# A change to a kernel

A Trainium2 kernel in raw Bass. Each change is traced through the code before it is run; then its result is given, and at the end why.

## The inputs

From the reference program:

~~~python
D_MODEL = 1024
BATCH = 1
SEQ = 512
DEPTH = 1
D_MIX = D_MODEL
ATTN_HEADS = 8
HEAD_DIM = 64
D_ATTN = ATTN_HEADS * HEAD_DIM
CONV_GROUPS = 8
D_CONV = D_MIX - D_ATTN
CONV_WIDTH = 3
IDX_HEADS = 8
IDX_DIM = 64
MAX_TOPK = 256
Q_BLOCK = 128
PEER_HEADS = 8
PEER_KEYS = 128
PEER_EXPERTS = PEER_KEYS * PEER_KEYS
PEER_HALF = 128
PEER_QDIM = 2 * PEER_HALF
PEER_TOPK = 16
EPS = 1e-6
SPLITS = [D_ATTN, D_ATTN, D_ATTN, D_CONV, D_CONV, D_CONV, IDX_HEADS * IDX_DIM, IDX_DIM, IDX_HEADS]
D_IN = sum(SPLITS)
CHUNK = 64
A_HEADS = 8
A_HEAD_DIM = 64
A_WIDTH = A_HEADS * A_HEAD_DIM
A_LEFT_CHUNKS = 8
A_BAND = (A_LEFT_CHUNKS + 1) * CHUNK
A_REL_CLIP = 256
A_N_REL = (CHUNK - 1) + A_REL_CLIP + 1
B_HEADS = 4
B_HEAD_DIM = 128
B_WIDTH = B_HEADS * B_HEAD_DIM
B_CONV = 4
C_WINDOWS = (2, 4, 8, 16)
C_GROUPS = 4
C_GROUP_DIM = 128
C_WIDTH = C_GROUPS * C_GROUP_DIM
N_BRANCH = 3
D_IN_2 = 3 * A_WIDTH + 4 * B_WIDTH + 2 * B_HEADS + C_WIDTH + N_BRANCH * D_MODEL
MOE_GROUPS = 4
def setup_inputs(seed=0):
    out = dict(first_inputs(seed))
    for name, value in second_inputs(seed + 1).items():
        if name != "x":
            out[name + "_2"] = value
    for name, value in third_inputs(seed + 2).items():
        if name != "x":
            out[name + "_3"] = value
    return out
def setup_inputs(seed=0):
    import zlib
    import numpy as np
    out = dict(_drawn_inputs(seed))
    spreads = {}
    factors = {'q_norm_w': 4.012,
     'k_norm_w': 4.426,
     'conv_b': 3.709,
     'gdn_dt_bias_2': 5.288,
     'norm_gain_3': 8.0,
     'w_in_3': 5.509,
     'b_forget_3': 8.0,
     'fox_qk_gain_3': 8.0,
     'moba_qk_gain_3': 8.0,
     'swa_qk_gain_3': 8.0,
     'sinks_3': 64.0,
     'w_out_3': 5.464,
     'rel_bias_3': 8.0}
    for name, (base, spread) in spreads.items():
        noise = np.random.default_rng([zlib.crc32(name.encode()), seed]).standard_normal(out[name].shape)
        drawn = base * np.exp(spread * noise) if base else spread * noise
        out[name] = __import__('jax').numpy.asarray(drawn.astype(out[name].dtype))
    for name, factor in factors.items():
        out[name] = (out[name] * factor).astype(out[name].dtype)
    return out
~~~

## The kernel

This version passes the check below. Parts that the changes do not touch are left out, as marked.

~~~python
import math
from contextlib import ExitStack
import numpy as np
import concourse.bass as bass
from concourse import mybir
ALU = mybir.AluOpType
ACT = mybir.ActivationFunctionType
AX = mybir.AxisListType.X
F32 = mybir.dt.float32
U32 = mybir.dt.uint32
I32 = mybir.dt.int32
F32R = mybir.dt.float32r
P = 128
L = 512
NT = L // P
D = 1024
KD = D // P
# ... lines 18 to 34 left out
    def sem(self, name):
        s = self.nc.alloc_semaphore(f"{self.tag}_{name}")
        self.sems.append(s)
        return s
# ... lines 39 to 45 left out
        self.eng, self.sem, self.n = eng, sem, 0
# ... lines 47 to 55 left out
def tile(t):
    return slice(t * P, (t + 1) * P)
# ... lines 58 to 80 left out
    return st.sb(name + "_high", shape, F32R), st.sb(name + "_low", shape, F32R)
HEADS, HD = 8, 64
DA = HEADS * HD
# ... lines 84 to 99 stand in the diff
        v = st.sb("v", [P, 2, PT])
        ix = st.sb("ix", [P, 2, PT], U32)
        ixf = st.sb("ixf", [P, 2, PT])
        combo = st.sb("combo", [P, PT * PT])
        ts = st.sb("ts", [P, 2, PT])
        pos = st.sb("pos", [P, PT], U32)
        part = st.sb("part", [P, 2, PT], U32)
        partf = st.sb("partf", [P, 2, PT])
        pick = st.sb("pick", [P, 2, PT, PT])
        ef = st.sb("ef", [P, 2, PT])
        shift = st.sb("shift", [P, 2, PT])
        z = st.sb("z", [P, 1])
        uv = st.sb("uv", [P, R, 2, D])
        act_in = st.sb("act_in", [P, 2, PT])
# ... lines 114 to 120 stand in the diff
        uv_in = [st.sem(f"uv_in{i}") for i in range(R)]
        dotted, gelued, softened, weighed = st.sem("dotted"), st.sem("gelued"), st.sem("softened"), st.sem("weighed")
# ... lines 123 to 140 stand in the diff
            def _(pool):
                for g in range(G):
                    pool.wait_ge(chosen, g + 1)
                    for n in range(g * PT, (g + 1) * PT):
                        side, i = of_head(n)
                        if n >= R:
                            pool.wait_ge(added, n - R + 1)
                        pool.indirect_dma_start(uv[:, n % R, :, :].rearrange("p a d -> p (a d)"), None, A["peer_uv"],
                                                bass.IndirectOffsetOnAxis(ap=experts[:, side, i:i + 1], axis=0))\
# ... lines 150 to 168 stand in the diff
                        mm = nc.tensor.matmul(banks[h % 4][:, tile(j)], pqT[:, 2 * h + j, tile(0)], skT[:, 2 * h + j, :],
                                              start=True, stop=True)
                    mm.then_inc(scored, 1)
                def later_scores(t):
                    for b in range(4):
                        pe.wait_ge(moved, b + 5 if t == 1 else PH + 4 * (t - 2) + b + 1)
                        for j in range(4):
                            mm = nc.tensor.matmul(banks[b][:, tile(j)], pqT[:, 4 * b + j, tile(t)],
                                                  skT[:, 4 * b + j, :], start=True, stop=True)
                        mm.then_inc(scored, 1)
                def add_row(n):
                    t, m = place(n)
                    pe.wait_ge(diagonal, n + 1)
                    pe.wait_ge(uv_in[n % R], 16 * (n // R + 1))
                    for j in range(2):
# ... lines 184 to 202 stand in the diff
                        later_scores(1)
                for t in range(1, NT):
                    if t >= 2:
# ... lines 206 to 211 left out
            def _(act):
                def scores(t):
                    if t >= 2:
                        act.wait_ge(used, PH * (t - 1))
                    for b in range(4):
                        act.wait_ge(scored, PH + 4 * (t - 1) + b + 1)
                        nc.scalar.activation(s[:, t % 2, 4 * b:4 * b + 4, :], banks[b][:, :]
                                             .rearrange("p (j k) -> p j k", j=4), ACT.Copy).then_inc(moved, 1)
                def exponentials(g):
# ... lines 221 to 264 stand in the diff
                    if h == 5 and 1 <= t < NT - 1:
                        scores(t + 1)
            @block.vector
            def _(dve):
# ... lines 269 to 284 left out
                def keys(g):
                    t, h = divmod(g, PH)
                    dve.wait_ge(moved, PH + 4 * (t - 1) + h // 2 + 1 if t else h + 1)
                    yield from top16([(s[:, t % 2, 2 * h + a, :], v[:, a, :], ix[:, a, :]) for a in range(2)])
                    chain.step(nc.vector.tensor_copy(ixf[:, :, :], ix[:, :, :]))
                    nc.vector.tensor_tensor(combo[:, :].rearrange("p (i j) -> p i j", i=PT),
                                            v[:, 0, :].unsqueeze(2).broadcast_to([P, PT, PT]),
                                            v[:, 1, :].unsqueeze(1).broadcast_to([P, PT, PT]),
# ... lines 293 to 301 left out
                    for a in range(2):
                        chain.step(nc.vector.tensor_tensor(
                            pick[:, a], partf[:, a, :].unsqueeze(2).broadcast_to([P, PT, PT]),
                            C["iota16"].unsqueeze(1).broadcast_to([P, PT, PT]), ALU.is_equal))
                        yield
                    chain.join()
                    for a in range(2):
                        chain.step(nc.vector.tensor_tensor(
                            pick[:, a], pick[:, a], ixf[:, a, :].unsqueeze(1).broadcast_to([P, PT, PT]), ALU.mult))
# ... lines 311 to 314 left out
                    chain(nc.vector.scalar_tensor_tensor(ef[:, 0], ef[:, 0], float(PK), ef[:, 1], ALU.mult, ALU.add))
# ... lines 316 to 323 left out
                def softmax(g):
                    dve.wait_ge(exped, g + 1)
                    chain(nc.vector.reduce_sum(z[:, 0:1], shift[:, g % 2, :], AX))
                    chain(nc.vector.reciprocal(z[:, :], z[:, :]))
                    nc.vector.tensor_scalar(weights[:, g % 2, :], shift[:, g % 2, :], z[:, 0:1], None, ALU.mult)\
# ... lines 329 to 336 stand in the diff
                def dot(n):
                    t, m = place(n)
                    side, i = of_head(n)
                    dve.wait_ge(uv_in[n % R], 16 * (n // R + 1))
                    nc.vector.tensor_tensor_reduce(uv[:, n % R, 0, :], uv[:, n % R, 0, :], h2[:, t, :], 1.0, 0.0,
                                                   ALU.mult, ALU.add, act_in[:, side, i:i + 1]).then_inc(dotted, 1)
                def collect(t):
                    dve.wait_ge(added, (t + 1) * E)
                    for j in range(2):
                        nc.vector.tensor_copy(out[:, t, j * BANK:(j + 1) * BANK], acc[t % 2][j][:, :])\
# ... lines 347 to 352 left out
                def finish(steps):
                    for _ in steps:
                        pass
                finish(keys(0))
                for g in range(G):
                    t, h = divmod(g, PH)
                    coming = keys(g + 1) if g + 1 < G else iter(())
                    for i in range(PT):
                        n = g * PT + i
# ... lines 362 to 369 stand in the diff
                    if h == 2 and t:
                        collect(t - 1)
                    if t == NT - 1 and 3 <= h < 3 + NT - 1:
                        if h == 3:
# ... lines 374 to 380 stand in the diff
                    chain.step(nc.vector.tensor_tensor(out[:, NT - 1, side], acc[(NT - 1) % 2][j][:, :], gate_row[:, side], ALU.mult))
                chain.join()
                chain(nc.vector.tensor_tensor(x[:, NT - 1, :], x[:, NT - 1, :], out[:, NT - 1, :], ALU.add))
def first_mixer(nc, A, C, x, gate2):
    W = A["w_in"]
    KB = 1024
    with Stage(nc, "firsts") as st:
        arena = Arena(nc, st, 175 * KB)
# ... lines 389 to 396 left out
        h2 = arena.at(0, "h2", [P, NT, D])
        mod = arena.at(16 * KB, "mod", [P, 4, D])
        RAW = 3
        raw = arena.at(32 * KB, "raw", [P, RAW, 1024])
# ... lines 401 to 405 left out
        h2T = arena.at(72 * KB, "h2T", [P, KD, L])
# ... lines 407 to 432 left out
        pieces, starts, ends, now = [], [], [], 0.0
# ... lines 434 to 445 left out
        big, mid, spare, side = ([st.ps(f"{n}{i}") for i in range(2)] for n in ("acc", "mid", "spare", "side"))
# ... lines 447 to 449 left out
        high_done, low_done, bank_done = st.sem("w_high"), st.sem("w_low"), st.sem("bank_done")
        part_used, out_done = st.sem("part_used"), st.sem("out_done")
# ... lines 452 to 460 left out
        def wait_used(eng, p):
# ... lines 462 to 466 left out
            else:
                eng.wait_ge(out_done, 4)
# ... lines 469 to 489 left out
        def loads(sp_queue):
            yield -500.0
            sp_queue.dma_start(c_col[:, :], A["c_col"]).then_inc(c_in, 16)
            for n in range(8):
# ... lines 494 to 496 left out
                if n == 0:
                    sp_queue.dma_start(norm_row[:, :], A["norm1_w"].broadcast_to([P, D])).then_inc(rows_in, 16)
                    sp_queue.dma_start(mod1[:, :, :], A["b_ada"][:, 0:2 * D].rearrange("o (a n) -> o a n", a=2)
                                       .broadcast_to([P, 2, D])).then_inc(rows_in, 16)
                if 1 <= n <= 4:
                    sp_queue.dma_start(x[:, n - 1, :], A["x"][tile(n - 1), :]).then_inc(x_in[n - 1], 16)
            sp_queue.dma_start(C["all"], A["consts"]).then_inc(consts_in, 16)
            yield -60.0
            for dst, name in ((cw[:, :, :], "conv_w_col"), (cb[:, :], "conv_b_col"), (cgain[:, :], "conv_norm_col"),
                              (again[:, :], "attn_norm_col"), (qk_gain[:, :], "qk_norm_cols")):
                sp_queue.dma_start(dst, A[name]).then_inc(small_in, 16)
            for i, r in enumerate((2, 4, 3, 5)):
                sp_queue.dma_start(mod[:, i, :], A["b_ada"][:, r * D:(r + 1) * D].broadcast_to([P, D])).then_inc(mod_in, 16)
            yield 20.0
            sp_queue.wait_ge(rows_normed, NT)
            sp_queue.dma_start(norm_row[:, :], A["norm2_w"].broadcast_to([P, D])).then_inc(norm2_in, 16)
        def ada_in(sp_queue):
            for q in range(8 * (N_ADA - 4)):
                yield ada_key(q - 2) + 1.0
                if q >= 2:
                    sp_queue.wait_ge(ada_used, q - 1)
                j, k = 4 + q // 8, q % 8
                sp_queue.dma_start(ada_raw[:, q % 2, :], A["w_ada"][tile(k), column(j)]).then_inc(ada2_in[q % 2], 16)
            yield ada_key(8 * (N_ADA - 4)) + 8.0
            sp_queue.wait_ge(ada_out, N_ADA)
            sp_queue.dma_start(gate2, mod[0:1, 3, :]).then_inc(gate2_out, 16)
        def ada_tensor(pe):
# ... lines 524 to 534 left out
            for j in range(4, N_ADA):
# ... lines 536 to 542 left out
                nc.tensor.matmul(side[j % 2][:, :], C["ones"], ada_acc(j), start=True, stop=True).then_inc(ada_done, 1)
# ... lines 544 to 637 left out
        def weights_in(sp_queue):
            for p, piece in enumerate(pieces):
                yield -90.0 if p < RAW else starts[p - RAW] + 0.3 if p < HALF1 else split_key(p - RAW) + 2.0
                if p >= RAW:
                    sp_queue.wait_ge(low_done, p - RAW + 1)
                dst = raw[:, p % RAW, 0:piece["kb"] * piece["w"]].rearrange("p (k n) -> p k n", k=piece["kb"])
                sp_queue.dma_start(dst, piece["src"].rearrange("(k p) n -> p k n", p=P)).then_inc(loaded[p % RAW], 16)
# ... lines 645 to 653 left out
        def rounded(act):
            for p, piece in enumerate(pieces):
# ... lines 656 to 669 left out
                nc.scalar.activation(parts_of(p)[0], raw[:, p % RAW, 0:size], ACT.Copy).then_inc(high_done, 1)
        def rests(dve):
            for p, piece in enumerate(pieces):
# ... lines 673 to 676 left out
                nc.vector.tensor_tensor(wl, raw[:, p % RAW, 0:size], wh.bitcast(F32), ALU.subtract).then_inc(low_done, 1)
        def products(pe):
            for p, piece in enumerate(pieces[:HALF1]):
                name, m = piece["group"]
                yield starts[p]
                pe.wait_ge(low_done, p + 1)
# ... lines 683 to 686 left out
                if name == "out":
# ... lines 688 to 693 left out
                    for t in range(NT):
# ... lines 695 to 702 left out
                        if m == 3:
                            mm.then_inc(out_done, 1)
# ... lines 705 to 717 left out
            for t in range(NT):
                yield starts[HALF1] + 5.6 * t
                if t == 0:
                    pe.wait_ge(y_rooted, NT)
                    pe.wait_ge(scaled, n_works)
                    pe.wait_ge(low_done, len(pieces))
# ... lines 724 to 732 left out
                mm.then_inc(out_done, 1)
# ... lines 734 to 738 left out
        use = {g: i for i, g in enumerate(users)}
# ... lines 740 to 901 left out
        at = done_key("k", 3) + 19.0
# ... lines 903 to 1105 left out
        def spare_vector(dve):
# ... lines 1107 to 1113 left out
            for key, _, what, i in sorted(later):
# ... lines 1115 to 1141 left out
                else:
                    dve.wait_ge(y_normed, i + 1)
                    for b in range(4):
                        dve.wait_ge(y_high, 4 * i + b + 1)
                        nc.vector.scalar_tensor_tensor(yT[1][:, b, tile(i)], yr[:, b, tile(i)], again[:, b:b + 1],
                                                       yT[0][:, b, tile(i)].bitcast(F32), ALU.mult, ALU.subtract)\
# ... lines 1148 to 1153 stand in the diff
            return ends[HALF1 - 1] - 4.2 + 1.4 * t + 0.2
        def half1_key(t):
            return starts[HALF1] + 5.6 * (t + 1)
        def closed_vector(dve):
# ... lines 1158 to 1162 left out
            for key, what, t in sorted(later):
                yield key
                if what < 2:
                    n = NT * what + t
                    part = slice(BANK * what, BANK * what + BANK)
                    dve.wait_ge(out_done, n + 1)
# ... lines 1169 to 1178 left out
                elif what == 3:
# ... lines 1180 to 1184 left out
                    nc.vector.tensor_tensor(h2[:, t, :], h2[:, t, :], mod[:, 2, :], ALU.add).then_inc(h2_ready, 1)
                else:
                    dve.wait_ge(h2_turned, t + 1)
                    nc.vector.tensor_copy(h2T[turned_part(NT - 1, 1)], four(half0_banks[t % 4])).then_inc(h2_last, 1)
        def closed_scalar(act):
# ... lines 1190 to 1195 left out
            for key, what, t in sorted(later):
# ... lines 1197 to 1208 left out
                else:
# ... lines 1210 to 1212 left out
                    nc.scalar.activation(h2T[turned_part(t, half)], four(half0_banks[n % 4]), ACT.Copy).then_inc(h2_moved, 1)
        def closed_tensor(pe):
            for n in range(2 * NT):
# ... lines 1216 to 1220 left out
                for b in range(4):
                    tr = nc.tensor.transpose(half0_banks[n % 4][:, tile(b)], h2[:, t, tile(4 * half + b)], C["ident"])
                tr.then_inc(h2_turned, 1)
        with nc.Block(no_gpsimd_drain=True) as block:
            @block.sync
# ... lines 1226 to 1231 stand in the diff
                      closed_tensor(pe))
            @block.scalar
            def _(act):
                weave(rows_scalar(act), rounded(act), emptied_by_scalar(act), conv_scalar(act), spare_scalar(act),
                      rel_scalar(act), soft_scalar(act), closed_scalar(act))
            @block.vector
            def _(dve):
                weave(ada_vector(dve), rows_vector(dve), rests(dve), conv_vector(dve), spare_vector(dve), rel_vector(dve),
# ... lines 1240 to 1257 stand in the diff
BW = BH * BD
WINDOWS = (2, 4, 8, 16)
PADW = max(WINDOWS)
GROUPS, PER_GROUP = 4, 8
NE = GROUPS * PER_GROUP
FF = 512
# ... lines 1264 to 1292 left out
    at = np.clip(distances(), -(CH - 1), A_CLIP) + CH - 1
# ... lines 1294 to 1307 left out
        A[n] = row(I[n + "_2"])
# ... lines 1309 to 1314 left out
        self.nc, self.tag, self.base = nc, st.tag, -(-nc.sbuf_base // 32) * 32
        st.sb("arena", [P, size // 4])
    def at(self, offset, name, shape, dt=F32):
        return self.nc.alloc_sbuf_tensor_at(f"{self.tag}_{name}", list(shape), dt, offset=self.base + offset)
# ... lines 1319 to 1334 left out
def mixers(nc, A, C, x):
    W = A["w_in_2"]
    KB = 1024
    with Stage(nc, "mixers") as st:
# ... lines 1339 to 1345 left out
        arena = Arena(nc, st, 175 * KB)
        xT = (arena.at(0, "xT_high", [P, KD, L], F32R), arena.at(16 * KB, "xT_low", [P, KD, L], F32R))
        yT_parts = (arena.at(0, "yT_high", [P, KD, L], F32R), arena.at(16 * KB, "yT_low", [P, KD, L], F32R))
        RAW = 3
        raw = arena.at(32 * KB, "raw", [P, RAW, 1024])
        high, low = (arena.at((44 + 8 * i) * KB, n, [P, 2, 1024], F32R) for i, n in enumerate(("high", "low")))
        at, qkv = 60 * KB, []
# ... lines 1353 to 1360 left out
        k_tm, v_tm, qkT, wT, uu, dec, Lm, QK, T, TT, Lx0, Lx1, kb, vb, S = work.values()
# ... lines 1362 to 1370 left out
        gate = {2: arena.at(late, "gate2", [P, KD, L]), 0: arena.at(late + 24 * KB, "gate0", [P, KD, L]),
# ... lines 1372 to 1386 left out
        pieces, starts, now = [], [], 0.0
# ... lines 1388 to 1429 left out
        high_done, low_done, bank_done = st.sem("w_high"), st.sem("w_low"), st.sem("bank_done")
# ... lines 1431 to 1433 left out
        gated = {n: st.sem(f"gate{n}_ready") for n in (0, 1, 2)}
# ... lines 1435 to 1443 left out
        part_used, out_done, closed = st.sem("part_used"), st.sem("out_done"), st.sem("closed")
# ... lines 1445 to 1463 left out
        def wait_used(eng, p):
# ... lines 1465 to 1469 left out
            else:
                eng.wait_ge(out_done, 4 * (i // 4) + 4)
        def wait_multiplied(eng, name, m):
            eng.wait_ge(bank_done, number[name, m] + 1)
        def weights_in(sp):
            for p, piece in enumerate(pieces):
                yield -100.0 if p < RAW else starts[max(0, p - RAW - 1)] + 0.3
                if p >= RAW:
                    sp.wait_ge(low_done, p - RAW + 1)
                dst = raw[:, p % RAW, 0:piece["kb"] * piece["w"]].rearrange("p (k n) -> p k n", k=piece["kb"])
                sp.dma_start(dst, piece["src"].rearrange("(k p) n -> p k n", p=P)).then_inc(loaded[p % RAW], 16)
        def products(pe):
            ready = {"o2": (pooled_low, 4), "o0": (band_low, 4), "o1": (delta_low, BH)}
            for p, piece in enumerate(pieces):
# ... lines 1484 to 1486 left out
                pe.wait_ge(low_done, p + 1)
# ... lines 1488 to 1490 left out
                for i, (name, m) in enumerate(piece["groups"]):
                    n = number[name, m]
                    if name == "out":
                        half, kp = divmod(m, 4)
                        pe.wait_ge(y_low, 2 * kp + 2)
                        for t in range(NT):
# ... lines 1497 to 1502 left out
                            if kp == 3:
                                mm.then_inc(out_done, 1)
# ... lines 1505 to 1537 left out
        def rounded(act):
            for p, piece in enumerate(pieces):
# ... lines 1540 to 1544 left out
                nc.scalar.activation(high[:, p % 2, 0:size], raw[:, p % RAW, 0:size], ACT.Copy).then_inc(high_done, 1)
        def rests(dve):
            for p, piece in enumerate(pieces):
# ... lines 1548 to 1550 left out
                nc.vector.tensor_tensor(low[:, p % 2, 0:size], raw[:, p % RAW, 0:size],
                                        high[:, p % 2, 0:size].bitcast(F32), ALU.subtract).then_inc(low_done, 1)
# ... lines 1553 to 1589 left out
        def gates_opened(act):
            for i in (2, 0, 1):
# ... lines 1592 to 1595 left out
                for part in range(2):
                    yield group_key[number[f"gate{i}", 4 * part + 3]] + 0.15
                    wait_emptied(act, f"gate{i}", 4 * part + 3)
# ... lines 1599 to 1636 left out
        def rows_closed(dve):
            for n in range(2 * NT):
                half, t = divmod(n, NT)
                yield group_key[number["out", 4 * half + 3]] - 4.0 + 1.5 * t
                dve.wait_ge(out_done, n + 1)
# ... lines 1642 to 1988 left out
        PE_STEPS, LV = 18, len(LEVELS) - 1
# ... lines 1990 to 2082 left out
        def delta_scalar(act, s):
            d, hs = stream_sems[s], slice(SH * s, SH * s + SH)
# ... lines 2085 to 2087 left out
            for t in range(NT):
                base = PE_STEPS * t
                yield hop(s, t, 1)
                act.wait_ge(d["pe"], base + 1)
# ... lines 2092 to 2094 left out
                act.wait_ge(d["pe"], base + 2)
# ... lines 2096 to 2100 left out
                act.wait_ge(d["pe"], base + 3)
                nc.scalar.activation(qkT[:, hs, :], half_bank(two), ACT.Copy).then_inc(d["qkT"], 1)
                for j in range(LV):
                    yield hop(s, t, 10 + 4 * j)
                    act.wait_ge(d["pe"], base + 4 + 2 * j)
                    nc.scalar.activation(X[:, hs, :], half_bank(two), ACT.Copy).then_inc(d["x"], 1)
                yield hop(s, t, 30)
                act.wait_ge(d["pe"], base + 14)
                nc.scalar.activation(wT[:, hs, :], half_bank(two), ACT.Copy).then_inc(d["wT"], 1)
                for c in range(2):
                    half = slice(CH * c, CH * c + CH)
                    yield hop(s, t, 34 + 4 * c)
                    act.wait_ge(d["pe"], base + 16 + 2 * c)
# ... lines 2114 to 2126 left out
        def delta_vector(dve, s):
            d, heads, hs = stream_sems[s], range(SH * s, SH * s + SH), slice(SH * s, SH * s + SH)
# ... lines 2129 to 2138 left out
            for t in range(NT):
                base = PE_STEPS * t
# ... lines 2141 to 2165 left out
                dve.wait_ge(d["pe"], base + 3)
# ... lines 2167 to 2181 left out
                for j in range(LV):
                    yield hop(s, t, 12 + 4 * j)
                    dve.wait_ge(d["pe"], base + 5 + 2 * j)
# ... lines 2185 to 2197 left out
                dve.wait_ge(d["pe"], base + 14)
                nc.vector.tensor_copy(uu[:, hs, :], half_bank(one)).then_inc(d["uu"], 1)
                dve.wait_ge(d["uu"], t + 1)
                for c in range(2):
                    half = slice(CH * c, CH * c + CH)
                    yield hop(s, t, 32 + 4 * c)
                    dve.wait_ge(d["pe"], base + 15 + 2 * c)
# ... lines 2205 to 2210 left out
                    dve.wait_ge(d["pe"], base + 16 + 2 * c)
# ... lines 2212 to 2267 left out
def routing(nc, A, C, x, st, f, rows):
    NL = GROUPS + NE
    raw, xg, ob, banks, wts, over, rows_in, rows_out, w_slot = (f[n] for n in ("raw", "xg", "ob", "banks", "wts", "over", "rows_in",
# ... lines 2271 to 2273 left out
    w_raw, w_high, w_low = st.sb("w_raw", [P, KD, NL]), st.sb("rw_high", [P, KD, NL], F32R), st.sb("rw_low", [P, KD, NL], F32R)
# ... lines 2275 to 2279 left out
    hits, before, pos, count = (st.sb(n, s) for n, s in (("hits", [P, NT, NE]), ("before", [P, NT, NE]), ("pos", [P, NT, NE]),
                                                         ("count", [P, NE])))
    at, most, facts = st.sb("at", [P, 2, NT]), st.sb("most", [P, 1]), st.sb("facts", [P, 2, NT, 4])
    filled, at_slot = (b.rearrange("p (c n) -> p c n", c=2 * NT) for b in (ob[:, 0, :], squares[:, :]))
    rows_loaded, router_loaded, last_loaded, x_stored, slots_made = (
        st.sem(n) for n in ("rows_loaded", "router_loaded", "last_loaded", "x_stored", "slots_made"))
    meaned, mean_ready, varied, rooted, x_ready, turned, x_high, x_low = (
        st.sem(n) for n in ("r_meaned", "r_mean_ready", "r_varied", "r_rooted", "r_x_ready", "r_turned", "r_x_high", "r_x_low"))
    eps_set, w_rounded, w_rest, routed, copied, lg_turned, cleared = (
        st.sem(n) for n in ("eps_set", "rw_rounded", "rw_rest", "routed", "routed_copied", "lg_turned", "xg_zeroed"))
# ... lines 2290 to 2356 left out
    def router_scalar(act):
        yield 9.5
        act.wait_ge(router_loaded, 32)
        nc.scalar.activation(w_high[:, :, :], w_raw[:, :, :], ACT.Copy).then_inc(w_rounded, 1)
# ... lines 2361 to 2390 left out
    def router_vector(dve):
# ... lines 2392 to 2399 left out
        nc.vector.tensor_tensor(w_low[:, :, :], w_raw[:, :, :], w_high[:, :, :].bitcast(F32), ALU.subtract).then_inc(w_rest, 1)
# ... lines 2401 to 2479 left out
    with nc.Block(no_gpsimd_drain=True) as block:
        @block.sync
        def _(sp):
            sp.dma_start(ob[:, 0, :], A["ln1_g"].broadcast_to([P, D])).then_inc(rows_loaded, 16)
            sp.dma_start(ob[:, 1, :], A["ln1_b"].broadcast_to([P, D])).then_inc(rows_loaded, 16)
            sp.dma_start(w_raw[:, :, :], A["router_w"].rearrange("(k p) n -> p k n", p=P)).then_inc(router_loaded, 16)
# ... lines 2486 to 2513 left out
def slotted_experts(nc, A, C, x, wts, over, rows):
    FB, HP, RAW, RING, XG = FF // P, KD // 2, 6, 3, 4
# ... lines 2516 to 2518 left out
    pieces = []
# ... lines 2520 to 2530 left out
    with Stage(nc, "slotted") as st:
        rows_in, rows_out, w_slot = st.sb("rows_in", [P, NE], U32), st.sb("rows_out", [P, NE], U32), st.sb("w_slot", [P, NE])
        raw = st.sb("raw", [P, RAW, HP * FF])
# ... lines 2534 to 2544 left out
        high_done, low_done, used = st.sem("w_high"), st.sem("w_low"), st.sem("w_used")
# ... lines 2546 to 2555 left out
        routing(nc, A, C, x, st, dict(raw=raw, xg=xg, ob=ob, high=high, low=low, wts=wts, over=over, rows_in=rows_in,
                                      rows_out=rows_out, w_slot=w_slot, x_rows=x_rows, results=results, scattered=scattered,
                                      weights_in=weights_in, RAW=RAW, act_h=act_h, banks=(*ps_x, *ps_h, ps_t, *ps_o, spare_bank)), rows)
        with nc.Block(no_gpsimd_drain=True) as block:
            @block.sync
            def _(sp):
                for p in range(RAW, len(pieces)):
                    sp.wait_ge(low_done, p - RAW + 1)
# ... lines 2564 to 2857 left out
GH = GW // HD
# ... lines 2859 to 2880 left out
WIN_AT = [P * t * (t + 1) // 2 for t in range(NT)]
ROWS_AT = 163 * 1024
def last_rows(nc):
    base = -(-nc.sbuf_base // 32) * 32
    return nc.alloc_sbuf_tensor_at("last_rows", [P, 3, D], F32, offset=base + ROWS_AT)
def third_block(nc, A, C, x, out, results, rows):
    W = A["w_in_3"]
    KB = 1024
    with Stage(nc, "third") as st:
        arena = Arena(nc, st, 175 * KB)
# ... lines 2891 to 2898 left out
        RAW = 3
        raw = arena.at(32 * KB, "raw", [P, RAW, 1024])
# ... lines 2901 to 2906 left out
        bias, gate = arena.at(132 * KB, "bias", [P, GH, WIN_AT[-1] + L]), arena.at(132 * KB, "gate", [P, KD, L])
        probs = arena.at(152 * KB, "probs", [P, 2, L])
        squares = arena.at(152 * KB, "squares", [P, D])
        lg, sp = arena.at(156 * KB, "lg", [P, 2, L]), arena.at(160 * KB, "sp", [P, 2, L])
# ... lines 2911 to 2930 left out
        pieces, starts, ends, now = [], [], [], 0.0
# ... lines 2932 to 2943 left out
        big, mid, spare, sb_bank = ([st.ps(f"{n}{i}") for i in range(2)] for n in ("acc", "mid", "spare", "stick"))
        out_banks = (*sb_bank, *mid, *spare, *big)
        loaded = [st.sem(f"w_loaded{i}") for i in range(RAW)]
        high_done, low_done, bank_done = st.sem("w_high"), st.sem("w_low"), st.sem("bank_done")
        part_used, out_done, closed, stored = st.sem("part_used"), st.sem("out_done"), st.sem("closed"), st.sem("stored")
# ... lines 2949 to 3138 left out
        use = {g: i for i, g in enumerate(users)}
# ... lines 3140 to 3215 left out
        at = done_key("ff", 0) + 23.0
# ... lines 3217 to 3649 left out
    I = {k: np.asarray(v) for k, v in I.items()}
    A = {"consts": np.concatenate(list(CONSTS.values()), axis=1)}
# ... lines 3652 to 3671 left out
def program(nc, A, out, blocks=(1, 2, 3)):
# ... lines 3673 to 3676 left out
        C = {name: consts[:, a:a + w] for name, (a, w) in CONST_AT.items()}
# ... lines 3678 to 3686 left out
def columns(v):
# ... lines 3688 to 3696 left out
    A = {n: nc.dram_tensor("in_" + n, a.shape, mybir.dt.from_np(a.dtype), kind="ExternalInput").ap()
         for n, a in arrays.items()}
# ... lines 3699 to 3702 left out
~~~

## The check

Each version is built for the chip and then run in the instruction-level simulator with its race detector on. The run must end, and the outputs must be finite and agree with the reference within bounds. A version can fail by a data race, a semaphore race, a deadlock, NaN or inf, wrong values, a read of memory that it has not written, or a refusal by the build. The simulator fills memory that was never written with NaN and refuses most reads of bytes that still belong to an earlier tile.

## Change 1, to the kernel above

~~~diff
--- before.py
+++ after.py
@@ -84,16 +84,19 @@
 TOPK = 128
 PH, PK, PT = 8, 128, 16
 TAKEN = -3e38
-def retrieval(nc, A, C, arena, h2, h2T, out, x, gate):
+def retrieval(nc, A, C, arena, h2, h2T, out, x, gate, w_first, skT):
     E, R, G, FEW = PH * PT, 10, NT * PH, 4
     N = G * PT
-    KB, NQ, AHEAD = 1024, 2 * PH, 10
-    pqT, skT = arena.at(16 * KB, "pqT", [P, NQ, L]), arena.at(48 * KB, "skT", [P, NQ, PK])
+    KB, NQ, AHEAD = 1024, 2 * PH, 6
+    pqT = arena.at(16 * KB, "pqT", [P, NQ, L])
     s = arena.at(56 * KB, "s", [P, 2, NQ, PK])
     gate_row = arena.at(16 * KB, "gate_row", [P, D])
     w_raw = arena.at(64 * KB, "w_raw", [P, 2, KD, P])
-    woven = {0: (10,), 1: (11,), 2: (12,), 3: (13,), 4: (14, 15)}
-    scores_after = {1: 5, 3: 6, 4: 7}
+    woven = {h: (AHEAD + 2 * h, AHEAD + 2 * h + 1) for h in range((NQ - AHEAD) // 2)}
+    scores_after = {h: AHEAD // 2 + h for h in woven}
+    firsts = [q * FEW for q in range(N // FEW - 1)] + [N - 4, N - 2, N - 1]
+    group_of = {n: q for q, n in enumerate(firsts)}
+    counts = [b - a for a, b in zip(firsts, firsts[1:] + [N])]
     with Stage(nc, "peer") as st:
         experts = st.sb("experts", [P, 2, PT], U32)
         weights = st.sb("weights", [P, 2, PT])
@@ -114,7 +117,8 @@
         diag = st.sb("diag", [P, 4, P])
         banks = [st.ps(f"s{i}") for i in range(4)]
         acc = [[st.ps(f"acc{i}{j}") for j in range(2)] for i in range(2)]
-        w_in, sk_in, multiplied, q_moved = [st.sem(f"wq_in{i}") for i in range(2)], st.sem("sk_in"), st.sem("multiplied"), st.sem("q_moved")
+        w_in, multiplied, q_moved = [st.sem(f"wq_in{i}") for i in range(4)], st.sem("multiplied"), st.sem("q_moved")
+        near_done, near_moved = st.sem("near_done"), st.sem("near_moved")
         scored, moved = st.sem("scored"), st.sem("scores_moved")
         shifted, exped, used, done = st.sem("shifted"), st.sem("exponentials"), st.sem("scores_used"), st.sem("chain")
         chosen = st.sem("experts_chosen")
@@ -123,18 +127,22 @@
         diagonal, added, stored, gate_in = st.sem("diagonal"), st.sem("added"), st.sem("stored"), st.sem("gate_in")
         def place(n):
             return n // E, n % E
+        def place_of(m):
+            return m % 4 if m < 12 else 2 + m % 2
+        def query_weights(m):
+            return w_raw[:, m % 2] if place_of(m) >= 2 else w_first[m % 2]
         def of_head(n):
             return n // PT % 2, n % PT
         with nc.Block(no_gpsimd_drain=True) as block:
             @block.sync
             def _(sp):
-                for m in range(NQ):
-                    if m >= 2:
+                for m in range(2, NQ):
+                    if m >= 12:
                         sp.wait_ge(multiplied, m - 1)
-                    sp.dma_start(w_raw[:, m % 2], A["peer_wq"][:, tile(m)].rearrange("(k p) n -> p k n", p=P))\
-                        .then_inc(w_in[m % 2], 16)
-                    if m == 1:
-                        sp.dma_start(skT[:, :, :], A["subkeys_T"]).then_inc(sk_in, 16)
+                    elif m >= 4:
+                        sp.wait_ge(multiplied, m - 3)
+                    sp.dma_start(query_weights(m), A["peer_wq"][:, tile(m)].rearrange("(k p) n -> p k n", p=P))\
+                        .then_inc(w_in[place_of(m)], 16)
                 sp.wait_ge(scored, PH + 4 * (NT - 1))
                 sp.dma_start(gate_row[:, :], gate.broadcast_to([P, D])).then_inc(gate_in, 16)
             @block.gpsimd
@@ -150,19 +158,26 @@
                             .then_inc(uv_in[n % R], 16)
             @block.tensor
             def _(pe):
+                def near_product(m):
+                    for k in range(KD):
+                        mm = nc.tensor.matmul(acc[0][m][:, 0:P], w_first[m][:, k, :], h2T[:, k, 0:P], start=(k == 0),
+                                              stop=(k == KD - 1))
+                    mm.then_inc(near_done, 1)
                 def product(m, k):
-                    if k == 0:
-                        pe.wait_ge(w_in[m % 2], 16 * (m // 2 + 1))
-                        if m >= 2:
-                            pe.wait_ge(q_moved, m - 1)
-                    mm = nc.tensor.matmul(acc[1][m % 2][:, :], w_raw[:, m % 2, k, :], h2T[:, k, :], start=(k == 0),
-                                          stop=(k == KD - 1))
+                    columns = slice(P, L) if m < 2 else slice(0, L)
+                    if k == 0 and m >= 2:
+                        rounds = sum(place_of(i) == place_of(m) for i in range(2, m + 1))
+                        pe.wait_ge(w_in[place_of(m)], 16 * rounds)
+                        pe.wait_ge(q_moved, m - 1)
+                    mm = nc.tensor.matmul(acc[1][m % 2][:, columns], query_weights(m)[:, k, :], h2T[:, k, columns],
+                                          start=(k == 0), stop=(k == KD - 1))
                     if k == KD - 1:
                         mm.then_inc(multiplied, 1)
                 def first_scores(h):
-                    pe.wait_ge(q_moved, 2 * h + 2)
                     if h == 0:
-                        pe.wait_ge(sk_in, 16)
+                        pe.wait_ge(near_moved, 2)
+                    else:
+                        pe.wait_ge(q_moved, 2 * h + 2)
                     if h >= 4:
                         pe.wait_ge(moved, h - 3)
                     for j in range(2):
@@ -184,19 +199,20 @@
                         mm = nc.tensor.matmul(acc[t % 2][j][:, :], diag[:, n % 4, :], uv[:, n % R, 1, j * BANK:(j + 1) * BANK],
                                               start=(m == 0), stop=(m == E - 1))
                     mm.then_inc(added, 1)
+                near_product(0)
+                near_product(1)
                 for m in range(AHEAD):
                     for k in range(KD):
                         product(m, k)
-                    if m >= 2 and m % 2 == 0:
-                        first_scores(m // 2 - 1)
-                first_scores(AHEAD // 2 - 1)
+                    if m == 0:
+                        first_scores(0)
+                    if m >= 3 and m % 2 == 1:
+                        first_scores(m // 2)
                 for h in range(PH):
-                    steps = [(m, k) for m in woven.get(h, ()) for k in range(KD)]
-                    per = len(steps) // KD
                     for i in range(PT):
                         add_row(h * PT + i)
-                        for step in steps[i * per:(i + 1) * per]:
-                            product(*step)
+                        if h in woven:
+                            product(woven[h][i // KD], i % KD)
                     if h in scores_after:
                         first_scores(scores_after[h])
                     if h == 5:
@@ -221,44 +237,50 @@
                     act.wait_ge(shifted, g + 1)
                     nc.scalar.activation(shift[:, g % 2, :], shift[:, g % 2, :], ACT.Exp).then_inc(exped, 1)
                 def gelu(q):
-                    side, i = of_head(q * FEW)
-                    act.wait_ge(dotted, (q + 1) * FEW)
-                    nc.scalar.activation(act_in[:, side, i:i + FEW], act_in[:, side, i:i + FEW], ACT.Gelu_apprx_tanh)\
+                    side, i = of_head(firsts[q])
+                    few = slice(i, i + counts[q])
+                    act.wait_ge(dotted, firsts[q] + counts[q])
+                    nc.scalar.activation(act_in[:, side, few], act_in[:, side, few], ACT.Gelu_apprx_tanh)\
                       .then_inc(gelued, 1)
                 def diagonals(q):
                     act.wait_ge(weighed, q + 1)
-                    for n in range(q * FEW, (q + 1) * FEW):
+                    for n in range(firsts[q], firsts[q] + counts[q]):
                         side, i = of_head(n)
                         if n >= 4:
                             act.wait_ge(added, n - 3)
                         nc.scalar.activation(diag[:, n % 4, :], C["ident"], ACT.Copy, scale=weights[:, side, i:i + 1])\
                           .then_inc(diagonal, 1)
+                def near_copied(m):
+                    act.wait_ge(near_done, m + 1)
+                    nc.scalar.activation(pqT[:, m, 0:P], acc[0][m][:, 0:P], ACT.Copy).then_inc(near_moved, 1)
                 def query_moved(m):
+                    columns = slice(P, L) if m < 2 else slice(0, L)
                     act.wait_ge(multiplied, m + 1)
-                    nc.scalar.activation(pqT[:, m, :], acc[1][m % 2][:, :], ACT.Copy).then_inc(q_moved, 1)
+                    nc.scalar.activation(pqT[:, m, columns], acc[1][m % 2][:, columns], ACT.Copy).then_inc(q_moved, 1)
                 def first_scores(h):
                     act.wait_ge(scored, h + 1)
                     nc.scalar.activation(s[:, 0, 2 * h:2 * h + 2, :], banks[h % 4][:, 0:2 * PK].rearrange("p (j k) -> p j k", j=2),
                                          ACT.Copy).then_inc(moved, 1)
+                near_copied(0)
+                near_copied(1)
+                first_scores(0)
                 for m in range(AHEAD):
                     query_moved(m)
                     if m >= 3 and m % 2 == 1:
-                        first_scores(m // 2 - 1)
-                    if m == 4:
+                        first_scores(m // 2)
+                    if m == 3:
                         exponentials(0)
-                first_scores(AHEAD // 2 - 1)
                 for g in range(G):
                     t, h = divmod(g, PH)
-                    for i in range(PT // FEW):
-                        q = g * (PT // FEW) + i
+                    mine = [q for q, n in enumerate(firsts) if n // PT == g]
+                    for i, q in enumerate(mine):
                         gelu(q)
                         diagonals(q)
                         if i == 2 and g + 1 < G:
                             exponentials(g + 1)
-                        if i == 2 and g < PH:
-                            for m in woven.get(g, ()):
-                                query_moved(m)
-                    if g < PH and g in scores_after:
+                        if i >= 2 and g in woven:
+                            query_moved(woven[g][i - 2])
+                    if g in scores_after:
                         first_scores(scores_after[g])
                     if g == 5:
                         scores(1)
@@ -329,8 +351,8 @@
                       .then_inc(softened, 1)
                     dve.wait_ge(softened, g + 1)
                 def weigh(q):
-                    side, i = of_head(q * FEW)
-                    few = slice(i, i + FEW)
+                    side, i = of_head(firsts[q])
+                    few = slice(i, i + counts[q])
                     dve.wait_ge(gelued, q + 1)
                     nc.vector.tensor_tensor(weights[:, side, few], weights[:, side, few], act_in[:, side, few],
                                             ALU.mult).then_inc(weighed, 1)
@@ -362,8 +384,8 @@
                         dot(n)
                         if i == 1:
                             softmax(g)
-                        if n >= FEW and i % FEW == 0:
-                            weigh(n // FEW - 1)
+                        if n and n in group_of:
+                            weigh(group_of[n] - 1)
                         for _ in range(3):
                             next(coming, None)
                     finish(coming)
@@ -374,7 +396,7 @@
                             dve.wait_ge(gate_in, 16)
                             dve.wait_ge(stored, 2 * (NT - 1))
                         finish(opened(h - 3))
-                weigh(N // FEW - 1)
+                weigh(len(firsts) - 1)
                 dve.wait_ge(added, N)
                 for j in range(2):
                     side = slice(j * BANK, (j + 1) * BANK)
@@ -1148,6 +1170,7 @@
                           .then_inc(y_low, 1)
         gated, closed, half_squared, whole, rooted2, h2_ready = (st.sem(n) for n in ("gated", "closed", "half_squared", "whole",
                                                                                      "rooted2", "h2_ready"))
+        query_in, subkeys = st.sem("query_in"), arena.at(48 * KB, "subkeys", [P, 2 * PH, PK])
         h2_chain, h2_turned, h2_moved, h2_last = (st.sem(n) for n in ("h2_chain", "h2_turned", "h2_moved", "h2_last"))
         og = temp
         def half0_key(t):
@@ -1226,6 +1249,13 @@
             def _(sp_queue):
                 weave(loads(sp_queue), weights_in(sp_queue), ada_in(sp_queue))
                 sp_queue.wait_ge(gate2_out, 16)
+                sp_queue.wait_ge(low_done, len(pieces))
+                for m in range(2):
+                    sp_queue.dma_start(raw[:, m, :].rearrange("p (k n) -> p k n", k=KD),
+                                       A["peer_wq"][:, tile(m)].rearrange("(k p) n -> p k n", p=P)).then_inc(query_in, 16)
+                sp_queue.wait_ge(out_done, 4)
+                sp_queue.dma_start(subkeys[:, :, :], A["subkeys_T"]).then_inc(query_in, 16)
+                sp_queue.wait_ge(query_in, 48)
             @block.tensor
             def _(pe):
                 weave(ada_tensor(pe), rows_tensor(pe), products(pe), spare_tensor(pe), rel_tensor(pe), soft_tensor(pe),
@@ -1240,18 +1270,19 @@
                       soft_vector(dve), closed_vector(dve))
                 dve.wait_ge(h2_moved, 2 * NT - 1)
                 dve.wait_ge(h2_last, 1)
-        return arena.base, h2, h2T
+        early = [raw[:, m, :].rearrange("p (k n) -> p k n", k=KD) for m in range(2)]
+        return arena.base, h2, h2T, early, subkeys
 def first_block(nc, A, C, x):
     KB = 1024
     with Stage(nc, "first") as blk:
         gate2 = nc.dram_tensor("gate2_row", (1, D), F32, kind="Internal").ap()
-        base, h2, h2T = first_mixer(nc, A, C, x, gate2)
+        base, h2, h2T, early, subkeys = first_mixer(nc, A, C, x, gate2)
         clear_spent_semaphores(nc)
         with Stage(nc, "ffn") as ffn:
             arena = Arena(nc, ffn, 88 * KB)
             assert arena.base == base
             out = arena.at(72 * KB, "out", [P, NT, D])
-            retrieval(nc, A, C, arena, h2, h2T, out, x, gate2)
+            retrieval(nc, A, C, arena, h2, h2T, out, x, gate2, early, subkeys)
 CH = 64
 A_CLIP = 256
 BH, BD = 4, 128
~~~

### Trace

1. The hunks in order.
- Header: `AHEAD` 10 to 6; `woven` = {0:(6,7), 1:(8,9), 2:(10,11), 3:(12,13), 4:(14,15)}; `scores_after` = {0:3 … 4:7}; new `firsts`, `group_of`, `counts`; `skT` becomes a parameter.
- Semaphores: four `w_in`; `near_done`, `near_moved` added; `sk_in` removed.
- Sync: loads m = 2..15 into four slots through `place_of` and `query_weights`.
- Tensor: `near_product` into `acc[0][m]`; `product` narrows its columns for m < 2; `first_scores(0)` waits on `near_moved`.
- Tensor main order: the new weave.
- Scalar: groups of variable size, `near_copied`, new order.
- `weigh` and its two call sites use `firsts`.
- `first_mixer`: `query_in`, `subkeys` at 48 KB, three late DMAs, and the new return values.

2. Late loads into `raw`. `raw` slots 0 and 1 lie at 32..40 KB. Their readers are `rounded` on ScalarE and `rests` on VectorE. `rests` reads `wh`, which `rounded` writes, so `low_done` reaching `len(pieces)` stands behind both. `sp_queue.wait_ge(low_done, len(pieces))` precedes the two DMAs. `wait_ge(query_in, 48)` counts all three DMAs in full, so the data has landed before the block ends. The shared semaphore is waited on only at its total.

3. `subkeys` at 48..56 KB (16 × 128 × 4 = 8192 bytes). Do other tensors of the mixer still use these bytes? The allocations between `raw` and `h2T` are left out. The DMA waits for `out_done` ≥ 4, which the `m == 3` matmuls of `products` raise. The last stage waits for `low_done` ≥ `len(pieces)` and then multiplies, through lines left out. `wait_used` uses the same `out_done` ≥ 4 as its signal that a weight part is free. Which bytes the last pieces occupy is not printed, so this point is neither closed nor shown to fail.

4. Addresses in `retrieval`. `pqT` is [P, 16, 512] fp32, 32 KB, at 16 KB, so it spans 16..48 KB. Row m occupies 16+2m..18+2m KB. `w_first[0]` is `raw[:, 0]` at 32..36 KB, which is `pqT` rows 8 and 9. `w_first[1]` at 36..40 KB is rows 10 and 11. `assert arena.base == base` makes the two bases equal. The slots `w_first` therefore share bytes with `pqT`, and every use needs tracing.

5. Slot use. `place_of` gives 0,1,2,3 repeating for m < 12, then 2,3,2,3. `w_first[0]` holds m = 0, 4, 8 and `w_first[1]` holds m = 1, 5, 9.
- Load m = 4 waits `multiplied` ≥ 1, after `product(0)`, which follows `near_product(0)`. The Trainium skill (TensorE: Matmul & The Clock Gate) states that matmuls complete in program order, so both readers are done.
- Load 8 waits ≥ 5, after product 4. Load 9 waits ≥ 6, after product 5.
- Loads 6 and 7 wait ≥ 3 and ≥ 4; loads 10 and 11 wait ≥ 7 and ≥ 8.
- Load 12 (slot 2, last held 10) waits ≥ 11, and load 15 (slot 3, last held 13) waits ≥ 14.
Each load waits for the previous tenant of its slot. `rounds` for m = 4 is 1, for m = 8 is 2, for m = 12 it counts 2, 6, 10, 12 = 4, giving 64. These match the loads on each semaphore.

6. Does `pqT` overwrite weights still needed? `query_moved(8)` writes 32..34 KB after `multiplied` ≥ 9, when product 8, the last reader of `w_first[0]`, is done. Row 9 follows `multiplied` ≥ 10. Rows 10 and 11 wait ≥ 11 and ≥ 12, after product 9, the last reader of `w_first[1]`. The last DMAs into those slots, loads 8 and 9, completed before the products that waited on them. No later load targets `w_first`, since m ≥ 12 maps to `w_raw`. Each row is written under the name `pqT` before it is read.

7. `w_raw` at 64..72 KB is `s[:, 1]`. `scores(1)` writes it after g = 5, and ScalarE has waited `multiplied` ≥ 16 in g = 4. The last weight reader is finished by then.

8. PSUM `acc[0][m]`. `near_product` writes it and `near_copied` reads it after `near_done`. `add_row(0)` rewrites both banks with `start=True`. TensorE has passed `wait_ge(near_moved, 2)` in `first_scores(0)` before that point. `acc[1]`: products 0 and 1 write columns 128..512, and product m ≥ 2 waits `q_moved` ≥ m−1, the copy of m−2 from the same bank. `add_row` of t = 1 follows `first_scores(7)`, which waits `q_moved` ≥ 16.

9. Coverage of `pqT` rows 0 and 1. Columns 0:128 come from `near_copied` and 128:512 from `query_moved`. `first_scores(0)` reads `tile(0)` only, after `near_moved` ≥ 2. `first_scores(h)` waits `q_moved` ≥ 2h+2. `later_scores(1)` follows `first_scores(7)`, when all 16 rows are complete.

10. Opening order, checked for a cycle.
- TensorE: near 0, near 1, p0, fs0, p1, p2, p3, fs1, p4, p5, fs2.
- ScalarE: nc0, nc1, fs0, qm0..qm3, fs1, exp0, qm4, qm5, fs2.
p2 needs qm0, which follows ScalarE's fs0, fed by TensorE's fs0. fs1 needs qm3. exp0 needs `shifted` 1 from `keys(0)`, which needs `moved` ≥ 1, already raised. `scored` and `moved` rise in h order, so the thresholds h+1 hold.

11. Woven part, h = 0. TensorE runs product 6 over rows 0..7 and product 7 over rows 8..15. Product 6 needs `q_moved` 5 and product 7 needs 6, both from the opening. ScalarE calls `query_moved(6)` at i = 2 after `diagonals(2)` (rows 8..11); product 6 ended at row 7. `query_moved(7)` comes at i = 3 after `diagonals(3)`, which releases rows 12..15. `weigh(3)` sits at n = 16 on VectorE, after `finish(keys(1))` (needs `moved` 2, from the opening) and `dot(16)`. Gather 16 waits `added` ≥ 7, free of this chain. `keys(3)` needs `moved` 4 from ScalarE's fs3 after g = 0, and it starts at n = 32, after `weigh(3)`. For h = 4, `keys(7)` starts at g = 6, after fs7. Product 8 needs `q_moved` 7 (i = 2 of g = 0) and product 9 needs 8. No cycle forms. `woven[g][i - 2]` sees i = 2, 3 only, as those heads have four groups.

12. Groups. N = 512; `firsts` = 0, 4, …, 504, 508, 510, 511, which is 130 groups; the last counts are 4, 2, 1, 1. At n = 508, 510, 511 VectorE weighs groups 126, 127, 128, and `weigh(129)` follows the loop. `gelu(127)` waits `dotted` ≥ 510, raised before `weigh(127)`, which comes after `dot(510)`. Gather 511 needs `added` ≥ 502, from group 125, weighed at n = 504. `diagonals` waits `added` ≥ n−3, always a row whose diagonal was issued earlier. The last head has six groups, and g = 31 is not in `woven`. The removed `sk_in` wait is replaced by `query_in` ≥ 48 in the earlier block.

13. Weighing. The printed lines show no cycle, no miscounted wait and no unwritten read. The riskiest printed access is `query_moved(8)` to `query_moved(11)` writing `pqT` over `w_first`, closed by `act.wait_ge(multiplied, m + 1)`. The open point is the `subkeys` DMA at 48..56 KB, guarded by `sp_queue.wait_ge(out_done, 4)` against tenants that are left out; a data race there is the likeliest way to fail. The forecast is a pass.

Verdict before the run: it passes the check (chance of passing: 66 in 100).

### Result

The version passed the check. It also gave the right result on a Trainium2 chip.

## Why change 1 passed

A near version failed with a data race:

~~~text
PsumBankConflict: PSUM bank conflict (core 0): Activation READ(peer_acc10) and the earlier PE WRITE(peer_acc10) both use PSUM bank 6, partitions 0-31, and nothing orders them: the earlier instruction is PE instruction #1337 and engine Activation is only synchronized with PE instructions through #1328.
Prior Instruction I-5792 :  PE Matmult out=[dt.float32@peer_acc10_set+128:[[512, 128], [1, 384]]] in=[dt.float32@firsts_h2T_66_set+128:[[4096, 128], [1, 384]], dt.float32@firsts_raw_57_set:[[3072, 128], [1, 128]]] start_tensor_calc=True stop_tensor_calc=False tile_size=(128, 128) tile_position=(0, 0) 
[cut]
~~~

From that version to this one:

~~~diff
--- before.py
+++ after.py
@@ -161,5 +161,5 @@
                 def near_product(m):
                     for k in range(KD):
-                        mm = nc.tensor.matmul(acc[1][m][:, 0:P], w_first[m][:, k, :], h2T[:, k, 0:P], start=(k == 0),
+                        mm = nc.tensor.matmul(acc[0][m][:, 0:P], w_first[m][:, k, :], h2T[:, k, 0:P], start=(k == 0),
                                               stop=(k == KD - 1))
                     mm.then_inc(near_done, 1)
@@ -253,5 +253,5 @@
                 def near_copied(m):
                     act.wait_ge(near_done, m + 1)
-                    nc.scalar.activation(pqT[:, m, 0:P], acc[1][m][:, 0:P], ACT.Copy).then_inc(near_moved, 1)
+                    nc.scalar.activation(pqT[:, m, 0:P], acc[0][m][:, 0:P], ACT.Copy).then_inc(near_moved, 1)
                 def query_moved(m):
                     columns = slice(P, L) if m < 2 else slice(0, L)
~~~

The easiest place to break was the PSUM bank that the new near products use. TensorE runs `near_product(0)`, `near_product(1)` and then `product(0, k)` with no wait, because `product` waits only under `if k == 0 and m >= 2`. Meanwhile ScalarE runs `near_copied(0)`, ordered only by `act.wait_ge(near_done, m + 1)`.

In the near version both used `acc[1][m]`. `product(0, k)` wrote columns 128..512 of `acc[1][0]`, the 384-column write to `peer_acc10` at +128 in I-5792. The unordered ScalarE read is likely `near_copied(0)` on columns 0:128; its line in the message is cut. The bytes are disjoint, but the bank is the same.

The rule comes from the Trainium skill (PSUM — Partial Sum Buffer): two engines on one bank and quadrant collide even at disjoint columns, so the guard is by bank, not address. The message agrees.

In this version the near products go to `acc[0][m]`, while `product` keeps `acc[1][m % 2]`. The next write to `acc[0]` is `add_row(0)`, behind `pe.wait_ge(near_moved, 2)` in `first_scores(0)`. ScalarE's reads of `acc[1]` in `query_moved` follow `multiplied`, and the next write to that bank waits `q_moved` ≥ m−1. The chip run also gave the right result.

The trace in hindsight. Step 8 decided it: it placed the near products in `acc[0][m]`, closed their reuse with `near_moved` ≥ 2, and traced `acc[1]` apart. It never stated the bank rule, and step 13 ranked the `pqT` overlap with `w_first` above it. Step 2's "`rests` reads `wh`, which `rounded` writes" and its ordering rested on left-out waits. Step 10's chain through `shifted` leaned partly on left-out lines; the wait on `moved` that step 11 gives to `keys(1)` is printed. Step 3 left the `subkeys` DMA at 48..56 KB open; the race detector found no conflict there, and the chip run matched.

To carry over. When a matmul result is split into column ranges written and evacuated at different times, check that an early copy-out never shares a PSUM bank with a later matmul that no semaphore orders behind it; disjoint columns do not protect it.
